# A change to a kernel

A Trainium2 kernel in Tile. Each change is traced through the code before it is run; then its result is given, and at the end why.

## The inputs

From the reference program:

~~~python
D_MODEL = 1024
BATCH = 1
SEQ = 512
DEPTH = 2
GRID_W = 64
CTX_LEN = 256
NORM_EPS = 1e-6
HEAD_DIM = 64
DIFF_HEADS = 4
DIFF_VDIM = 2 * HEAD_DIM
DIFF_WIDTH = DIFF_HEADS * DIFF_VDIM
DIFF_PROJ = 3 * DIFF_WIDTH
DIFF_SUBLN_EPS = 1e-5
Q_BLOCK = 128
ROPE_BASE = 10000.0
ROPE_AXIS_DIM = HEAD_DIM // 2
RWKV_HEADS = 8
RWKV_WIDTH = RWKV_HEADS * HEAD_DIM
DECAY_LORA = 64
ICLR_LORA = 64
GATE_LORA = 128
RWKV_PROJ = 3 * RWKV_WIDTH + DECAY_LORA + ICLR_LORA + GATE_LORA
RWKV_SPLITS = (RWKV_WIDTH, 2 * RWKV_WIDTH, 3 * RWKV_WIDTH, 3 * RWKV_WIDTH + DECAY_LORA, 3 * RWKV_WIDTH + DECAY_LORA + ICLR_LORA)
RWKV_GN_EPS = 64e-5
EVEN_PROJ = DIFF_PROJ + RWKV_PROJ
MIX_WIDTH = DIFF_WIDTH + RWKV_WIDTH
SSM_INNER = 2 * D_MODEL
SSM_HEAD_DIM = 64
SSM_HEADS = SSM_INNER // SSM_HEAD_DIM
SSM_GROUPS = 4
SSM_HEADS_PER_GROUP = SSM_HEADS // SSM_GROUPS
SSM_STATE = 128
SSM_CONV = 5
SSM_CHUNK = 128
SSM_CONV_CH = SSM_INNER + 2 * SSM_GROUPS * SSM_STATE
SSM_NORM_EPS = 1e-5
~~~

The reference program's inputs, by name, type and shape:

~~~text
x: float32 [1, 512, 1024]
c: float32 [1, 1024]
ctx: float32 [1, 256, 1024]
c_ctx: float32 [1024]
ada_w: float32 [2, 1024, 6144]
ada_b: float32 [2, 6144]
norm_mix: float32 [2, 1024]
norm_ffn: float32 [2, 1024]
ev_w_in: float32 [1, 1024, 3328]
ev_w_out: float32 [1, 1024, 1024]
diff_lambda: float32 [1, 4, 64]
diff_subln: float32 [1, 128]
rwkv_mu: float32 [1, 2, 1792]
rwkv_w0: float32 [1, 2, 512]
rwkv_w_up: float32 [1, 2, 64, 512]
rwkv_a0: float32 [1, 2, 512]
rwkv_a_up: float32 [1, 2, 64, 512]
rwkv_g_up: float32 [1, 128, 512]
rwkv_k_k: float32 [1, 512]
rwkv_k_a: float32 [1, 512]
rwkv_r_k: float32 [1, 8, 64]
rwkv_ln_w: float32 [1, 512]
rwkv_ln_b: float32 [1, 512]
ssm_w_in: float32 [1, 1024, 5184]
ssm_conv_w: float32 [1, 5, 3072]
ssm_conv_b: float32 [1, 3072]
ssm_dt_bias: float32 [1, 2, 32]
ssm_a_log: float32 [1, 2, 32]
ssm_d: float32 [1, 32]
ssm_norm_w: float32 [1, 2048]
ssm_w_out: float32 [1, 2048, 1024]
ffn_w_up: float32 [2, 1024, 5632]
ffn_conv_w: float32 [2, 3, 2816]
ffn_conv_b: float32 [2, 2816]
ffn_w_down: float32 [2, 2816, 1024]
final_norm: float32 [1024]
~~~

## The kernel

This version passes the check below. Parts that the changes do not touch are left out, as marked.

~~~python
import math
from contextlib import ExitStack
import numpy as np
import concourse.bass as bass
from concourse import mybir
F32 = mybir.dt.float32
F32R = mybir.dt.float32r
AF = mybir.ActivationFunctionType
ALU = mybir.AluOpType
AX = mybir.AxisListType
PSUM = bass.MemoryType.PSUM
DRAM = bass.MemoryType.DRAM
D = 1024
KD = 8
NCTX = 256
NLAT = 512
T = 768
EVEN = 3328
SSM_IN = 5184
HID = 2816
NH = 22
EPS = 1e-6
CDEC = math.exp(-0.5)
def param_layout():
    cols = {}
    n = 0
    for name, w in (
        ("ada_b", 96), ("norm_mix", 16), ("norm_ffn", 16), ("final_norm", 8),
        ("mu", 28), ("w0", 8), ("a0", 8), ("k_k", 4), ("k_a", 4), ("r_k", 4), ("ln_w", 4), ("ln_b", 4),
        ("subln", 1), ("lamv", 256), ("conv_w", 120), ("conv_b", 24), ("norm_w", 16), ("ffn_cw", 132),
        ("ffn_cb", 44), ("dt_bias", 1), ("a_log", 1), ("d", 16),
    ):
        cols[name] = (n, w)
        n += w
    return cols, n
PCOLS, NPAR = param_layout()
def const_layout():
    cols = {}
    n = 0
    for name, w in (("ident", 128), ("bd", 128), ("mask", 128), ("triu", 128), ("tril", 128), ("rc", 512), ("rs", 512)):
        cols[name] = (n, w)
        n += w
    return cols, n
CCOLS, NCST = const_layout()
def shape_constants():
    p = np.arange(128)
    c = np.zeros((128, NCST), np.float32)
    def put(name, v):
        o, w = CCOLS[name]
        c[:, o:o + w] = v
# ... lines 51 to 53 left out
    s = (p % 64)[:, None]
    put("mask", np.concatenate([s < t[None, :], s <= t[None, :]], axis=1))
    put("triu", p[:, None] <= p[None, :])
    put("tril", p[:, None] >= p[None, :])
    tok = np.arange(NLAT)
    inv = (np.float32(10000.0) ** (-np.arange(0, 32, 2, dtype=np.float32) / np.float32(32))).astype(np.float32)
    pos = np.stack([tok // 64, tok % 64]).astype(np.float32)
    axis = (p // 32) % 2
    ang = (pos[axis] * inv[p % 16][:, None]).astype(np.float32)
    sign = np.where(p % 32 < 16, -1.0, 1.0)[:, None]
    put("rc", np.cos(ang.astype(np.float64)))
    put("rs", sign * np.sin(ang.astype(np.float64)))
    return c
def host_layout(inp):
    f = {k: np.asarray(v) for k, v in inp.items()}
    par = np.zeros((128, NPAR), np.float32)
    def put(name, v):
        o, w = PCOLS[name]
        par[:, o:o + w] = v
    def cols(v):
        return np.ascontiguousarray(v).reshape(-1, 128).T
    for name, key in (
        ("ada_b", "ada_b"), ("norm_mix", "norm_mix"), ("norm_ffn", "norm_ffn"), ("final_norm", "final_norm"),
# ... lines 77 to 83 left out
    put("dt_bias", np.tile(f["ssm_dt_bias"].reshape(64), 2)[:, None])
    put("a_log", np.tile(f["ssm_a_log"].reshape(64), 2)[:, None])
    put("d", np.repeat(f["ssm_d"].reshape(16, 2), 64, axis=1).T)
    allx = np.concatenate([f["ctx"][0], f["x"][0]], axis=0)
    xT = np.ascontiguousarray(allx.reshape(T, KD, 128).transpose(2, 1, 0))
    cT = np.ascontiguousarray(np.stack([f["c"][0], f["c_ctx"]], axis=-1).reshape(KD, 128, 2).transpose(1, 0, 2))
    lora = np.concatenate([f["rwkv_w_up"][0], f["rwkv_a_up"][0]], axis=1).transpose(1, 0, 2)
    return {
        "xT": xT, "cT": cT, "par": par, "cst": shape_constants(),
        "ada_w": f["ada_w"], "ev_w_in": f["ev_w_in"][0], "ev_w_out": f["ev_w_out"][0],
# ... lines 94 to 97 left out
SEG_ALL = ((1, 0, NCTX), (0, NCTX, T))
SEG_LAT = ((0, 0, NLAT),)
def build(tc, a, out, dump=None, stop=None):
    nc = tc.nc
    V, S, G, PE, SY = nc.vector, nc.scalar, nc.gpsimd, nc.tensor, nc.sync
    if dump is None:
        def dump(name, ap):
            return None
    def act(o, i, func, bias=0.0, scale=1.0, **kw):
        S.activation(out=o, in_=i, func=func, bias=bias, scale=scale, **kw)
    def tt(o, x, y, op):
        V.tensor_tensor(out=o, in0=x, in1=y, op=op)
    def ts(o, x, s1, op0, s2=None, op1=None):
        if op1 is None:
            V.tensor_scalar(out=o, in0=x, scalar1=s1, scalar2=None, op0=op0)
        else:
            V.tensor_scalar(out=o, in0=x, scalar1=s1, scalar2=s2, op0=op0, op1=op1)
    def stt(o, x, s, y, op0, op1):
        V.scalar_tensor_tensor(out=o, in0=x, scalar=s, in1=y, op0=op0, op1=op1)
    def split(hi, lo, src):
        act(hi, src, AF.Copy)
        tt(lo, src, hi.bitcast(F32), ALU.subtract)
    MUL, ADD, SUB, MAX, MIN = ALU.mult, ALU.add, ALU.subtract, ALU.max, ALU.min
    with ExitStack() as es:
        cp = es.enter_context(tc.tile_pool(name="cp", bufs=1))
        wp = es.enter_context(tc.tile_pool(name="wp", bufs=3))
        pd = None
        wsp = None
        dr = es.enter_context(tc.tile_pool(name="dr", bufs=1, space=DRAM))
        par = cp.tile([128, NPAR], F32, name="par")
        cst = cp.tile([128, NCST - 1024], F32, name="cst")
        SY.dma_start(out=par, in_=a["par"])
        SY.dma_start(out=cst, in_=a["cst"][:, 0:NCST - 1024])
        def P(name, i=0, n=1):
            o, w = PCOLS[name]
            return par[:, o + i:o + i + n]
        def C(name):
            o, w = CCOLS[name]
            return cst[:, o:o + w]
        ident = C("ident")
        bd = C("bd")
        small = cp.tile([128, 16], F32, name="small")
        V.memset(small[:, 0:1], 1.0)
        ones = small[:, 0:1]
        mod = cp.tile([128, 2, 48, 2], F32, name="mod")
        am = cp.tile([128, 2, 2, 8, 2], F32, name="am")
        cs = cp.tile([128, KD, 32], F32, name="cs")
        V.memset(cs, 0.0)
        ct = cp.tile([128, KD, 2], F32, name="ct")
        SY.dma_start(out=ct, in_=a["cT"])
        act(cs[:, :, 0:2], ct, AF.Silu)
        def wload(src, k, m):
            w = wp.tile([128, 8, 128], F32, tag="ws", name="ws")
            SY.dma_start(out=w[:, 0:k, 0:m], in_=src.rearrange("(k p) m -> p k m", p=128))
            return w[:, 0:k, 0:m]
        def wsplit(src, k):
            w = wload(src, k, 128)
            hi = wsp.tile([128, 8, 128], F32R, tag="wh", name="wh")[:, 0:k, :]
            lo = wsp.tile([128, 8, 128], F32R, tag="wl", name="wl")[:, 0:k, :]
            split(hi, lo, w)
            return hi, lo
        def mm3(ps, whl, xhl, k0, nk, segs, first=True, last=True, xk0=0):
            wh, wl = whl
            xh, xl = xhl
            for k in range(nk):
                for j, (w, x) in enumerate(((wh, xh), (wh, xl), (wl, xh))):
                    for po, lo, hi in segs:
                        PE.matmul(ps[:, po:po + hi - lo], lhsT=w[:, k0 + k, :], rhs=x[:, xk0 + k, lo:hi],
                                  start=(first and k == 0 and j == 0), stop=(last and k == nk - 1 and j == 2))
        DSEG = ((256, 0, NCTX), (512, NCTX, T))
        LSEG = ((512, 0, NLAT),)
        LSEG_OFF = ((512, NCTX, T),)
        def dense_ps():
            return pd.tile([128, 1024], F32, tag="d", name="dps")
        def ada(layer, blocks, pool, tag="t", bufs=2):
            for b0 in range(blocks[0], blocks[1], 4):
                ps = pool.tile([128, 512], F32, tag=tag, name="adaps", bufs=bufs)
                for g in range(4):
                    b = b0 + g
                    w = wload(a["ada_w"][layer][:, b * 128:(b + 1) * 128], KD, 128)
                    for k in range(KD):
                        PE.matmul(ps[32 * g:32 * g + 32, 0:128], lhsT=cs[:, k, :], rhs=w[:, k, :],
                                  start=(k == 0), stop=(k == KD - 1))
                ev = wp.tile([128, 128], F32, tag="adaev", name="adaev", bufs=2)
                act(ev, ps[:, 0:128], AF.Copy)
                PE.transpose(ps[:, 128:256], ev, ident)
                tt(mod[:, layer, b0:b0 + 4, :],
                   ps[:, 128:256].rearrange("p (g c) -> p g c", g=4)[:, :, 0:2],
                   P("ada_b", layer * 48 + b0, 4).unsqueeze(2).to_broadcast([128, 4, 2]), ADD)
        def prep_am(layer, which, pname):
            stt(am[:, layer, which], mod[:, layer, 8 + 24 * which:16 + 24 * which, :], 1.0,
                P(pname, layer * 8, 8).unsqueeze(2).to_broadcast([128, 8, 2]), ADD, MUL)
        def rsqrt_small(v, n):
            w = wp.tile([128, 4, 48], F32, tag="rsq", name="rsq", bufs=2)
            r, t = w[:, 0, 0:n], w[:, 1, 0:n]
            act(r, v, AF.Sqrt)
            V.reciprocal(out=r, in_=r)
            tt(t, r, r, MUL)
            tt(t, t, v, MUL)
            ts(t, t, -0.5, MUL, 1.5, ADD)
            tt(r, r, t, MUL)
            return r
        def bcast_rows(ps, off, r, nt):
            for i in range(nt):
                PE.matmul(ps[:, off + i * 128:off + (i + 1) * 128], lhsT=r[:, i:i + 1].to_broadcast([128, 128]),
                          rhs=ident, start=True, stop=True)
        def bcast_heads(ps, off, r, nt):
            for i in range(nt):
                for e in range(2):
                    PE.matmul(ps[64 * e:64 * e + 64, off + i * 128:off + (i + 1) * 128],
                              lhsT=r[:, 2 * i + e:2 * i + e + 1].to_broadcast([128, 64]), rhs=ident, start=True, stop=True)
        def norm_rows(x, sqf, n, nk, col, scale, eps):
            nt = n // 128
            ps = dense_ps()
            for k in range(nk):
                sq = sqf(k)
                act(sq, x(k), AF.Square)
                for i in range(nt):
                    PE.matmul(ps[:, 16 * i:16 * i + 1], lhsT=sq[:, i * 128:(i + 1) * 128], rhs=col,
                              start=(k == 0 and i == 0), stop=(k == nk - 1 and i == nt - 1))
            v = wp.tile([128, 48], F32, tag="rsv", name="rsv", bufs=2)[:, 0:nt]
            ts(v, ps[:, 0:16 * nt].rearrange("p (i c) -> p i c", c=16)[:, :, 0], scale, MUL, eps, ADD)
            r = rsqrt_small(v, nt)
            bcast_rows(ps, 1024 - n, r, nt)
            return ps[:, 1024 - n:1024]
        def norm_mod(pool, x, h, layer, which, segs, n):
            rs = norm_rows(lambda k: x[:, k, :], lambda k: pool.tile([128, n], F32, tag="sq", name="sq", bufs=2),
                           n, KD, ones, 1.0 / D, EPS)
            hh, hl = h
            for k in range(KD):
                t = pool.tile([128, n], F32, tag="nt", name="nt", bufs=2)
                tt(t, x[:, k, :], rs, MUL)
                for c, lo, hi in segs:
                    act(t[:, lo:hi], t[:, lo:hi], AF.Identity, bias=mod[:, layer, 24 * which + k, c:c + 1],
                        scale=am[:, layer, which, k, c:c + 1])
                split(hh[:, k, :], hl[:, k, :], t)
        xspill = dr.tile([128, KD, T], F32, name="xspill")
        projd = dr.tile([4, 128, 4, T], F32, name="projd")
        attd = dr.tile([128, 4, T], F32, name="attd")
        rwd = dr.tile([128, 4, T], F32, name="rwd")
        with ExitStack() as e0:
            pr0 = e0.enter_context(tc.tile_pool(name="pr0", bufs=1))
            wa = pr0.tile([128, T], F32, name="wa")
            gs = pr0.tile([128, T], F32, name="gs")
            with ExitStack() as e1:
                pd = e1.enter_context(tc.tile_pool(name="pd", bufs=3, space=PSUM))
                wsp = e1.enter_context(tc.tile_pool(name="wsp", bufs=2))
                p0 = e1.enter_context(tc.tile_pool(name="p0", bufs=1))
                pp = e1.enter_context(tc.tile_pool(name="pp", bufs=2, space=PSUM))
                hh = p0.tile([128, KD, T], F32R, name="hh")
                hl = p0.tile([128, KD, T], F32R, name="hl")
                with tc.tile_pool(name="px", bufs=1) as px:
                    x = px.tile([128, KD, T], F32, name="x")
                    SY.dma_start(out=x, in_=a["xT"])
                    ada(0, (0, 16), pp)
                    prep_am(0, 0, "norm_mix")
                    norm_mod(px, x, (hh, hl), 0, 0, SEG_ALL, T)
# ... lines 255 to 257 left out
                if stop == "h0":
                    return
                hs = (hh, hl)
                p0 = e1.enter_context(tc.tile_pool(name="p0b", bufs=1))
                rot = p0.tile([128, 1024], F32, name="rot")
                SY.dma_start(out=rot, in_=a["cst"][:, NCST - 1024:NCST])
                NS = ((256, 0, 512), (512, 0, 256))
                lam = p0.tile([128, 8], F32, name="lam")
                lv = p0.tile([128, 2, 64], F32, name="lv")
                lsrc = P("lamv", 0, 256).rearrange("p (a b c) -> p a b c", a=2, b=2)
                tt(lv, lsrc[:, :, 0, :], lsrc[:, :, 1, :], MUL)
                V.reduce_sum(out=lam[:, 0:2], in_=lv, axis=AX.X)
                act(lam[:, 2:4], lam[:, 0:2], AF.Exp)
                tt(lam[:, 4:5], lam[:, 3:4], lam[:, 2:3], SUB)
                lam_init = 0.8 - 0.6 * math.exp(0.0)
                ts(lam[:, 5:6], lam[:, 4:5], -lam_init, ADD)
                nlam = lam[:, 5:6]
                subw = p0.tile([128, 1], F32, name="subw")
                ts(subw, P("subln"), 1.0 - lam_init, MUL)
                ot = p0.tile([128, 4, T], F32, name="ot")
                def proj0(m, base):
                    ps = dense_ps()
                    w = wsplit(a["ev_w_in"][:, base + m * 128:base + (m + 1) * 128], KD)
                    mm3(ps, w, hs, 0, KD, DSEG)
                    return ps
                def rope(ps, nm):
                    o = p0.tile([128, T], F32, tag=nm, name=nm, bufs=2)
                    act(o[:, 0:NCTX], ps[:, 256:512], AF.Copy)
                    sh = p0.tile([128, NLAT], F32, tag="rsh", name="rsh", bufs=1)
                    V.stream_shuffle(sh, ps[:, 512:1024], [(i + 16) % 32 for i in range(32)])
                    tt(o[:, NCTX:T], ps[:, 512:1024], rot[:, 0:512], MUL)
                    tt(sh, sh, rot[:, 512:1024], MUL)
                    tt(o[:, NCTX:T], o[:, NCTX:T], sh, ADD)
                    return o
                def tr_evac(src_cols, hi, lo):
                    n = len(src_cols)
                    ps = pp.tile([128, 512], F32, tag="t", name="tps", bufs=2)
                    for i, sc in enumerate(src_cols):
                        PE.transpose(ps[:, i * 128:(i + 1) * 128], sc, ident)
                    v = ps[:, 0:n * 128].rearrange("p (n c) -> p n c", c=128)
                    split(hi, lo, v)
                def softmax_units(qT, kT, q0, nq, nk, vbase, aTh, aTl):
                    st = p0.tile([128, 8], F32, tag="st", name="st", bufs=2)
                    pr = p0.tile([128, 2, T], F32, tag="pr", name="pr", bufs=1)
                    sps = [dense_ps(), dense_ps()]
                    for c in range(0, nk, 512):
                        w = min(nk - c, 512)
                        for m in range(2):
                            r = slice(64 * m, 64 * m + 64)
                            PE.matmul(sps[m][:, c:c + w], lhsT=qT[r, q0:q0 + 128], rhs=kT[r, c:c + w], start=True, stop=True)
                    for m in range(2):
                        V.reduce_max(out=st[:, m:m + 1], in_=sps[m][:, 0:nk], axis=AX.X)
                    ts(st[:, 2:4], st[:, 0:2], -0.125, MUL)
                    for m in range(2):
                        act(pr[:, m, 0:nk], sps[m][:, 0:nk], AF.Exp, bias=st[:, 2 + m:3 + m], scale=0.125,
                            accum_out=st[:, 4 + m:5 + m])
                    V.reciprocal(out=st[:, 6:8], in_=st[:, 4:6])
                    tt(st[:, 7:8], st[:, 7:8], nlam, MUL)
                    aa = p0.tile([128, T], F32, tag="aa", name="aa", bufs=2)
                    ts(aa[:, 0:nk], pr[:, 1, 0:nk], st[:, 7:8], MUL)
                    stt(aa[:, 0:nk], pr[:, 0, 0:nk], st[:, 6:7], aa[:, 0:nk], MUL, ADD)
                    for k0 in range(0, nk // 128, 4):
                        k1 = min(k0 + 4, nk // 128)
                        tr_evac([aa[:, kk * 128:(kk + 1) * 128] for kk in range(k0, k1)],
                                aTh[:, k0:k1, nq * 128:(nq + 1) * 128], aTl[:, k0:k1, nq * 128:(nq + 1) * 128])
                def attention(h, qT, kT, vT):
                    vh = p0.tile([128, 6, 128], F32R, tag="vh", name="vh", bufs=1)
                    vl = p0.tile([128, 6, 128], F32R, tag="vl", name="vl", bufs=1)
                    for k0, k1 in ((0, 4), (4, 6)):
                        tr_evac([vT[:, kk * 128:(kk + 1) * 128] for kk in range(k0, k1)], vh[:, k0:k1, :], vl[:, k0:k1, :])
                    for q0, nqt, nk, o0 in ((0, 2, 256, 0), (256, 4, T, 256)):
                        aTh = p0.tile([128, 6, 512], F32R, tag="aTh", name="aTh", bufs=1)
                        aTl = p0.tile([128, 6, 512], F32R, tag="aTl", name="aTl", bufs=1)
                        for qq in range(nqt):
                            softmax_units(qT, kT, q0 + qq * 128, qq, nk, 0, aTh, aTl)
                        po = pp.tile([128, 512], F32, tag="t", name="tps", bufs=2)
                        n = nqt * 128
                        for kk in range(nk // 128):
                            for j, (w, xx) in enumerate(((vh, aTh), (vh, aTl), (vl, aTh))):
                                PE.matmul(po[:, 0:n], lhsT=w[:, kk, :], rhs=xx[:, kk, 0:n],
                                          start=(kk == 0 and j == 0), stop=(kk == nk // 128 - 1 and j == 2))
                        act(ot[:, h, o0:o0 + n], po[:, 0:n], AF.Copy)
                for h in range(4):
                    ps = proj0(8 + h, 0)
                    vT = p0.tile([128, T], F32, tag="vT", name="vT", bufs=1)
                    act(vT, ps[:, 256:1024], AF.Copy)
                    kT = rope(proj0(4 + h, 0), "kT")
                    qT = rope(proj0(h, 0), "qT")
                    dump("q%d" % h, qT)
                    dump("k%d" % h, kT)
                    attention(h, qT, kT, vT)
                for h in range(4):
                    rs = norm_rows(lambda k: ot[:, h, :], lambda k: p0.tile([128, T], F32, tag="sqa", name="sqa", bufs=1),
# ... lines 351 to 354 left out
                muc = p0.tile([128, 14], F32, name="muc")
                tt(muc, P("mu", 0, 14), P("mu", 14, 14), ADD)
                ts(muc, muc, -1.0, MUL, 1.0, ADD)
                def tshift(j):
                    ps = proj0(j, 1536)
                    o = p0.tile([128, T], F32, tag="tsh", name="tsh", bufs=3)
                    act(o, ps[:, 256:1024], AF.Copy, scale=muc[:, j:j + 1])
                    for lo, hi in ((0, NCTX), (NCTX, T)):
                        stt(o[:, lo + 1:hi], ps[:, 256 + lo:256 + hi - 1], P("mu", j), o[:, lo + 1:hi], MUL, ADD)
                        stt(o[:, lo:hi - 1], ps[:, 256 + lo + 1:256 + hi], P("mu", 14 + j), o[:, lo:hi - 1], MUL, ADD)
                    return o
                o = tshift(12)
                act(wa[0:64, :], o[0:64, :], AF.Tanh)
                act(wa[64:128, :], o[64:128, :], AF.Copy)
                o = tshift(13)
                act(gs, o, AF.Tanh, scale=0.5)
                ts(gs, gs, 0.5, MUL, 0.5, ADD)
                for j in (4, 5, 6, 7, 0, 1, 2, 3, 8, 9, 10, 11):
# ... lines 373 to 375 left out
                    if q == 1:
                        kr = p0.tile([128, T], F32, tag="kr", name="kr", bufs=1)
                        act(kr, o, AF.Copy, scale=P("k_k", j % 4))
                        sq = p0.tile([128, T], F32, tag="sqa", name="sqa", bufs=1)
                        act(sq, kr, AF.Square)
                        ps = dense_ps()
                        for i in range(6):
                            PE.matmul(ps[:, 2 * i:2 * i + 2], lhsT=sq[:, i * 128:(i + 1) * 128], rhs=bd[:, ::64],
                                      start=(i == 0), stop=(i == 5))
                        v = wp.tile([128, 48], F32, tag="rsv", name="rsv", bufs=2)[:, 0:12]
# ... lines 386 to 390 left out
                if stop == "att":
                    dump("pb", projd)
                    return
            with ExitStack() as e2:
                pw = e2.enter_context(tc.tile_pool(name="pw", bufs=1))
                pq = e2.enter_context(tc.tile_pool(name="pq", bufs=2, space=PSUM))
                lora = pw.tile([128, 2, 512], F32, name="lora")
                SY.dma_start(out=lora, in_=a["lora"])
                gup = pw.tile([128, 512], F32, name="gup")
                SY.dma_start(out=gup, in_=a["g_up"])
                hb = pw.tile([128, 24], F32, name="hb")
# ... lines 402 to 405 left out
                bdr = pw.tile([128, 4, 128], F32, name="bdr")
                bdm = pw.tile([128, 128], F32, name="bdm")
# ... lines 408 to 410 left out
                rmask = pw.tile([128, 1024], F32, name="rmask")
# ... lines 412 to 414 left out
                HALF = ((0, slice(0, 64), slice(64, 128)), (1, slice(64, 128), slice(0, 64)))
                def load_slice(q, t0, nm):
                    t = pw.tile([128, 4, 256], F32, tag=nm, name=nm, bufs=1)
                    SY.dma_start(out=t, in_=projd[q, :, :, t0:t0 + 256])
                    return t
                state = [None, None]
                kds, yts = {}, {}
                first = {}
                for gi in range(3):
                    chunks = {}
                    mt = pw.tile([128, 32, 64], F32, tag="mt", name="mt", bufs=1)
                    for d in range(2):
# ... lines 427 to 434 left out
                        sg = pw.tile([128, 4, 256], F32, tag="sg", name="sg", bufs=1)
                        ta = pw.tile([128, 4, 256], F32, tag="ta", name="ta", bufs=1)
                        for m2 in range(2):
                            zp = pq.tile([128, 2, 256], F32, tag="za", name="za")
                            ap_ = pq.tile([128, 2, 256], F32, tag="za", name="za")
                            for mm in range(2):
                                m = 2 * m2 + mm
                                PE.matmul(zp[:, mm, :], lhsT=lora[0:64, d, m * 128:(m + 1) * 128], rhs=wv[0:64, :],
                                          start=True, stop=True)
                                PE.matmul(ap_[:, mm, :], lhsT=lora[64:128, d, m * 128:(m + 1) * 128], rhs=wv[64:128, :],
                                          start=True, stop=True)
                            for mm in range(2):
                                m = 2 * m2 + mm
                                act(sg[:, m, :], zp[:, mm, :], AF.Tanh, bias=hb[:, 4 * d + m:4 * d + m + 1], scale=0.5)
                                act(ta[:, m, :], ap_[:, mm, :], AF.Tanh, bias=hb[:, 8 + 4 * d + m:9 + 4 * d + m], scale=0.5)
                        sgf = sg.rearrange("p m t -> p (m t)")
                        ts(sgf, sgf, 0.5, MUL, 0.5, ADD)
                        V.tensor_tensor_scan(out=sgf, data0=rmask, data1=sgf, initial=0.0, op0=MUL, op1=ADD)
                        wx = pw.tile([128, 4, 4, 65], F32, tag="wx", name="wx", bufs=1)
                        V.memset(wx[:, :, :, 0:1], 1.0)
                        act(wx[:, :, :, 1:65], sg.rearrange("p m (c t) -> p m c t", t=64), AF.Exp, scale=-CDEC)
                        act(sg, sg, AF.Exp, scale=CDEC)
                        kd = pw.tile([128, 4, 256], F32, tag="kd", name="kd", bufs=1)
                        for m in range(4):
# ... lines 459 to 463 left out
                        if t0 not in kds:
                            kds[t0] = pw.tile([128, 4, 256], F32, tag="kds", name="kds", bufs=2)
# ... lines 466 to 468 left out
                        g1 = pw.tile([128, 4, 4, 2, 64], F32, tag="g1", name="g1", bufs=1)
                        for par_, own, oth in HALF:
                            for src, slot in ((ta, par_), (kd, 1 - par_)):
                                tt(g1[own, :, :, slot, :].rearrange("p m c t -> p (m c) t"),
                                   src[own].rearrange("p m (c t) -> p (m c) t", t=64),
                                   sg[own].rearrange("p m (c t) -> p (m c) t", t=64), MUL)
                        vs_ = load_slice(2, t0, "slv")
                        if d == 1:
                            vr = pw.tile([128, 4, 256], F32, tag="vr", name="vr", bufs=1)
                            act(vr, vs_[:, :, ::-1], AF.Copy)
                        else:
                            vr = vs_
                        for c in range(4):
                            ck = {}
                            chunks[d, c] = ck
                            cs_ = slice(c * 64, c * 64 + 64)
                            z = pw.tile([128, 4, 2, 128], F32, tag="z", name="z", bufs=8)
                            for par_, own, oth in HALF:
                                tt(z[own, :, par_, 0:64], kkv[own, :, cs_], wx[own, :, c, 0:64], MUL)
                                tt(z[own, :, par_, 64:128], rv[own, :, cs_], wx[own, :, c, 1:65], MUL)
                            wc = pw.tile([128, 4], F32, tag="wc", name="wc", bufs=8)
                            V.tensor_copy(wc, wx[:, :, c, 64])
                            ar = pw.tile([128, 4, 64], F32, tag="ar", name="ar", bufs=8)
                            gp = [pq.tile([128, 4, 128], F32, tag="g", name="g") for _ in range(2)]
                            for m in range(4):
                                for par_, own, oth in HALF:
                                    PE.matmul(gp[par_][:, m, :],
                                              lhsT=g1[own, m, c].rearrange("p s t -> p (s t)"),
                                              rhs=z[own, m, par_, :], start=True, stop=True)
                            u0 = d * 16 + c * 4
                            for par_, own, oth in HALF:
                                p_ = gp[par_]
                                tt(mt[own, u0:u0 + 4, :], p_[own, :, 0:64],
# ... lines 502 to 506 left out
                            kb = pw.tile([128, 4, 128], F32, tag="kb", name="kb", bufs=8)
                            tp = pq.tile([128, 4, 128], F32, tag="g", name="g")
# ... lines 509 to 511 left out
                            vv = pw.tile([128, 4, 2, 64], F32, tag="vv", name="vv", bufs=8)
                            ck.update(z=z, wc=wc, ar=ar, kb=kb, vv=vv, t0=t0)
                            if c % 2 == 1:
                                tp = pq.tile([128, 4, 128], F32, tag="g", name="g")
# ... lines 516 to 520 left out
                    dd = pw.tile([128, 32, 32], F32, tag="dd", name="dd", bufs=1)
                    dt_ = pw.tile([128, 32, 32], F32, tag="dt", name="dt", bufs=1)
                    xt = pw.tile([128, 32, 64], F32, tag="xt", name="xt", bufs=1)
# ... lines 524 to 534 left out
                    x1 = pw.tile([128, 32, 32], F32, tag="x1", name="x1", bufs=1)
# ... lines 536 to 541 left out
                    for st_ in range(2):
                        for u2 in range(2):
                            mp = pq.tile([128, 16, 32], F32, tag="g", name="g")
# ... lines 545 to 559 left out
                    for c in range(4):
                        for d in range(2):
# ... lines 562 to 572 left out
                            rp = pq.tile([128, 4, 64], F32, tag="c", name="c", bufs=3)
# ... lines 574 to 576 left out
                            rh = pw.tile([128, 4, 64], F32, tag="rh", name="rh", bufs=2)
                            act(rh, rp, AF.Copy)
                            yp = pq.tile([128, 4, 64], F32, tag="c", name="c", bufs=3)
# ... lines 580 to 583 left out
                            up = pq.tile([128, 4, 64], F32, tag="c", name="c", bufs=3)
# ... lines 585 to 589 left out
                            sp = pq.tile([128, 4, 64], F32, tag="c", name="c", bufs=3)
# ... lines 591 to 596 left out
                            nst = pw.tile([128, 4, 64], F32, tag="st%d" % d, name="st", bufs=2)
# ... lines 598 to 603 left out
                            if t0 not in yts:
                                yts[t0] = pw.tile([128, 4, 256], F32, tag="yt", name="yt", bufs=2)
# ... lines 606 to 613 left out
                    for t0 in ((0,), (), (256, 512))[gi]:
# ... lines 615 to 619 left out
                        for m2 in range(2):
                            ms = slice(2 * m2, 2 * m2 + 2)
                            ps = pq.tile([128, 2, 256], F32, tag="g", name="g")
# ... lines 623 to 625 left out
                            ps = pq.tile([128, 2, 256], F32, tag="g", name="g")
# ... lines 627 to 629 left out
                        sq = pw.tile([128, 4, 256], F32, tag="sg", name="sg", bufs=1)
                        act(sq, y, AF.Square)
                        ps = pq.tile([128, 512], F32, tag="g", name="g")
# ... lines 633 to 637 left out
                        v = wp.tile([128, 48], F32, tag="rsv", name="rsv", bufs=2)[:, 0:16]
                        ts(v, ps[:, 0:16], 1.0 / 64, MUL, 64e-5, ADD)
                        r = rsqrt_small(v, 16)
                        for m2 in range(2):
                            ms = slice(2 * m2, 2 * m2 + 2)
                            ps = pq.tile([128, 2, 256], F32, tag="g", name="g")
# ... lines 644 to 654 left out
                            ps = pq.tile([128, 2, 256], F32, tag="g", name="g")
# ... lines 656 to 665 left out
                if stop == "rwkv":
                    dump("rw", rwd)
                    dump("mod", mod)
                    return
        def residual(x, ps, layer, gidx, m, segs, off):
            for c, lo, hi in segs:
                stt(x[:, m, lo:hi], ps[:, off + lo:off + hi], mod[:, layer, gidx * 8 + m, c:c + 1], x[:, m, lo:hi], MUL, ADD)
        def ffn(layer, x, segs, n, msegs, pool):
            off = 1024 - n
            hh = pool.tile([128, KD, n], F32R, name="fhh")
            hl = pool.tile([128, KD, n], F32R, name="fhl")
# ... lines 677 to 679 left out
            def upj(col):
                ps = dense_ps()
                mm3(ps, wsplit(up[:, col * 128:(col + 1) * 128], KD), (hh, hl), 0, KD, msegs)
                return ps
            for j0, j1 in ((0, 8), (8, 16), (16, 22)):
                acts = []
                for j in range(j0, j1):
                    ps = upj(NH + j)
                    t = pool.tile([128, n], F32, tag="fg", name="fg", bufs=2)
# ... lines 689 to 696 left out
                    ah = pool.tile([128, n], F32R, tag="ah", name="ah", bufs=12)
                    al = pool.tile([128, n], F32R, tag="al", name="al", bufs=12)
# ... lines 699 to 707 left out
        def load_split(pool, dst, k, src, n):
            f = pool.tile([128, n], F32, tag="lsp", name="lsp", bufs=3)
            SY.dma_start(out=f, in_=src)
            split(dst[0][:, k, :], dst[1][:, k, :], f)
        with ExitStack() as e3:
            pxr = e3.enter_context(tc.tile_pool(name="pxr", bufs=1, side="right"))
            x = pxr.tile([128, KD, T], F32, name="x0")
            SY.dma_start(out=x, in_=a["xT"])
            with ExitStack() as e:
                pd = e.enter_context(tc.tile_pool(name="pd1", bufs=3, space=PSUM))
                wsp = e.enter_context(tc.tile_pool(name="wsp1", bufs=2))
                pm = e.enter_context(tc.tile_pool(name="pm", bufs=1))
                mix = (pm.tile([128, KD, T], F32R, name="mh"), pm.tile([128, KD, T], F32R, name="ml"))
# ... lines 721 to 727 left out
            with ExitStack() as e:
                pd = e.enter_context(tc.tile_pool(name="pd2", bufs=4, space=PSUM))
                wsp = e.enter_context(tc.tile_pool(name="wsp2", bufs=2))
                pf = e.enter_context(tc.tile_pool(name="pf", bufs=1))
# ... lines 732 to 735 left out
            gyd = dr.tile([16, 128, NLAT], F32, name="gyd")
            SY.dma_start(out=xspill, in_=x)
            with ExitStack() as e:
                pd = e.enter_context(tc.tile_pool(name="pd3", bufs=2, space=PSUM))
                ps_ = e.enter_context(tc.tile_pool(name="ps3", bufs=4, space=PSUM))
                wsp = e.enter_context(tc.tile_pool(name="wsp3", bufs=2))
                ph = e.enter_context(tc.tile_pool(name="ph", bufs=1))
                h1 = (ph.tile([128, KD, T], F32R, name="h1h"), ph.tile([128, KD, T], F32R, name="h1l"))
                with tc.tile_pool(name="pn", bufs=1) as pn:
                    norm_mod(pn, x, h1, 1, 0, SEG_ALL, T)
                e3.close()
                def sps(w=512):
                    return ps_.tile([128, 512], F32, tag="s", name="sps")[:, 0:w]
                def proj1(c0, msegs):
                    ps = dense_ps()
                    mm3(ps, wsplit(a["ssm_w_in"][:, c0:c0 + 128], KD), h1, 0, KD, msegs)
                    return ps
                pm = e.enter_context(tc.tile_pool(name="pm1", bufs=1))
                ch = pm.tile([128, NLAT], F32R, name="ch")
                eh = pm.tile([128, NLAT], F32R, name="eh")
                nbt = pm.tile([128, 4, 64], F32, name="nbt")
                wdt = pm.tile([128, 6, 64], F32, name="wdt")
                dec = pm.tile([128, 4, 64], F32, name="dec")
                i2 = pm.tile([128, 64], F32R, name="i2")
                idr = pm.tile([128, 128], F32R, name="idr")
                mneg = pm.tile([128, 2, 4, 128], F32R, name="mneg")
                tt(i2, ident[:, 0:64], ident[:, 64:128], ADD)
                act(idr, ident, AF.Copy)
                BIG = 2.0 ** 100
                for d, nm in ((0, "triu"), (1, "tril")):
                    ts(mneg[:, d], C(nm).unsqueeze(1).to_broadcast([128, 4, 128]), BIG, MUL, -BIG, ADD)
                R = slice(64, 128)
                RF, RB = slice(64, 96), slice(96, 128)
                with tc.tile_pool(name="pt", bufs=1) as pt:
                    def tl(nm):
                        return pt.tile([128, T], F32, name=nm)[R]
# ... lines 772 to 794 left out
                    na = pt.tile([128, 1], F32, name="na")
# ... lines 796 to 799 left out
                    rm = pt.tile([128, T], F32, name="rm")
# ... lines 801 to 805 left out
                    cum = pt.tile([128, T], F32, name="cum")
                    daf = pt.tile([128, T], F32, name="daf")
# ... lines 808 to 812 left out
                    wtt = pt.tile([128, T], F32, name="wtt")
# ... lines 814 to 818 left out
                    ec = pt.tile([128, NLAT], F32, name="ec")
                    act(ec[R], cl, AF.Exp)
                    for dst, src in ((ch, cl), (eh, ec[R])):
                        hi_ = pt.tile([128, NLAT], F32R, tag="hi_", name="hi_", bufs=1)
# ... lines 823 to 825 left out
                    et = pt.tile([128, 4], F32, name="et")
                    act(et[RF], ec[RF, 127::128], AF.Copy)
                    act(et[RB], ec[RB, 0::128], AF.Copy)
                    dg = pt.tile([128, 4, 64], F32, name="dg")
                    onm = pt.tile([128, 128], F32, name="onm")
# ... lines 831 to 844 left out
                pm = e.enter_context(tc.tile_pool(name="pm2", bufs=1))
                def conv1(ps, ci, segs, off, o):
                    n = o.shape[-1]
                    cw = [P("conv_w", i * 24 + ci) for i in range(5)]
                    act(o, ps[:, off:1024], AF.Identity, bias=P("conv_b", ci), scale=cw[2])
                    for _, lo, hi in segs:
                        for i in (0, 1, 3, 4):
                            s_ = i - 2
                            a0, a1 = lo + max(0, -s_), hi - max(0, s_)
                            stt(o[:, a0:a1], ps[:, off + a0 + s_:off + a1 + s_], cw[i], o[:, a0:a1], MUL, ADD)
                    act(o, o, AF.Silu)
                def to_tok(dst, src, nt):
                    for i0 in range(0, nt, 4):
                        i1 = min(nt, i0 + 4)
                        ps = sps()
                        for i in range(i0, i1):
                            PE.transpose(ps[:, (i - i0) * 128:(i - i0 + 1) * 128], src[:, i * 128:(i + 1) * 128], ident)
                        act(dst[:, i0:i1, :], ps[:, 0:(i1 - i0) * 128].rearrange("p (n c) -> p n c", c=128), AF.Copy)
                for g in range(4):
                    bf = pm.tile([128, T], F32, tag="bf", name="bf")
                    conv1(proj1(4096 + g * 128, DSEG), 16 + g, SEG_ALL, 256, bf)
                    bt = pm.tile([128, 6, 128], F32, tag="bt", name="bt")
                    to_tok(bt, bf, 6)
                    cf = pm.tile([128, NLAT], F32, tag="cf", name="cf", bufs=2)
                    conv1(proj1(4608 + g * 128, LSEG_OFF), 20 + g, SEG_LAT, 512, cf)
                    cb = pm.tile([128, NLAT], F32, tag="cb", name="cb")
# ... lines 871 to 875 left out
                    xt_ = pm.tile([128, 6, 512], F32, tag="xt", name="xt", bufs=2)
                    xf = []
                    for j in range(4):
                        o = pm.tile([128, T], F32, tag="xf", name="xf", bufs=4)
# ... lines 880 to 883 left out
                    for j in range(4):
                        o = pm.tile([128, NLAT], F32, tag="sz", name="sz", bufs=5)
# ... lines 886 to 889 left out
                    for d in range(2):
                        hs0 = slice(d * 32 + 8 * g, d * 32 + 8 * g + 8)
                        def xw_of(tt_):
                            xw = pm.tile([128, 512], F32, tag="xw", name="xw", bufs=2)
                            tt(xw.rearrange("p (h q) -> p h q", h=8), xt_[:, tt_, :].rearrange("p (h q) -> p h q", h=8),
                               wdt[:, tt_, hs0].unsqueeze(2).to_broadcast([128, 8, 64]), MUL)
                            return xw
# ... lines 897 to 900 left out
                        hc = pm.tile([128, 512], F32, tag="hst", name="hst", bufs=9)
                        act(hc, ps, AF.Copy)
                        hst[d][order[0]] = hc
                        for n_ in range(3):
# ... lines 905 to 907 left out
                            hn = pm.tile([128, 512], F32, tag="hst", name="hst", bufs=9)
# ... lines 909 to 914 left out
                    for j in range(4):
                        yb = ps_.tile([128, 512], F32, tag="y", name="y", bufs=1) if False else None
                        mms = []
                        for e_ in range(2):
                            hd = 8 * g + 2 * j + e_
                            ex = []
                            for d in range(2):
# ... lines 922 to 925 left out
                                x_ = pm.tile([128, 512], F32, tag="ex", name="ex", bufs=3)
# ... lines 927 to 930 left out
                            m_ = pm.tile([128, 512], F32, tag="m_", name="m_", bufs=2)
# ... lines 932 to 934 left out
                        t1 = pm.tile([128, 512], F32, tag="t1", name="t1", bufs=2)
                        t2 = pm.tile([128, 512], F32, tag="t2", name="t2", bufs=1)
                        for d, t_ in ((0, t1), (1, t2)):
                            ix = d * 32 + 8 * g + 2 * j
                            sel = pm.tile([128, 2, 64], F32R, tag="sel", name="sel", bufs=2)
# ... lines 940 to 957 left out
                        gt = pm.tile([128, 512], F32, tag="gy", name="gy", bufs=5)
# ... lines 959 to 961 left out
                    for j in range(4):
                        sq = pm.tile([128, 512], F32, tag="t2", name="t2", bufs=1)
# ... lines 964 to 967 left out
                    v = wp.tile([128, 48], F32, tag="rsv", name="rsv", bufs=2)[:, 0:4]
# ... lines 969 to 977 left out
        with ExitStack() as e3:
            pxr = e3.enter_context(tc.tile_pool(name="pxr1", bufs=1, side="right"))
            x = pxr.tile([128, KD, NLAT], F32, name="x1")
            SY.dma_start(out=x, in_=xspill[:, :, NCTX:T])
            with ExitStack() as e:
                pd = e.enter_context(tc.tile_pool(name="pd4", bufs=3, space=PSUM))
                wsp = e.enter_context(tc.tile_pool(name="wsp4", bufs=2))
                pm = e.enter_context(tc.tile_pool(name="pm4", bufs=1))
                mix = (pm.tile([128, 16, NLAT], F32R, name="mh1"), pm.tile([128, 16, NLAT], F32R, name="ml1"))
# ... lines 987 to 995 left out
            with ExitStack() as e:
                pd = e.enter_context(tc.tile_pool(name="pd5", bufs=4, space=PSUM))
                wsp = e.enter_context(tc.tile_pool(name="wsp5", bufs=2))
                pf = e.enter_context(tc.tile_pool(name="pf1", bufs=1))
                ffn(1, x, SEG_LAT, NLAT, LSEG, pf)
                rs = norm_rows(lambda k: x[:, k, :], lambda k: pf.tile([128, NLAT], F32, tag="sq", name="sq", bufs=2),
                               NLAT, KD, ones, 1.0 / D, EPS)
                for k in range(KD):
                    o = pf.tile([128, NLAT], F32, tag="nt", name="nt", bufs=2)
                    stt(o, x[:, k, :], P("final_norm", k), rs, MUL, MUL)
                    SY.dma_start(out=out[:, k, :], in_=o)
_OUT = (128, KD, NLAT)
def kernel(**inputs):
# ... lines 1009 to 1013 left out
    aps = {k[3:]: nc.dram_tensor(k, v.shape, mybir.dt.from_np(v.dtype), kind="ExternalInput").ap() for k, v in arrays.items()}
    out = nc.dram_tensor("out_0", _OUT, F32, kind="ExternalOutput").ap()
# ... lines 1016 to 1021 left out
~~~

## The check

Each version is built for the chip and then run in the instruction-level simulator with its race detector on. The run must end, and the outputs must be finite and agree with the reference within bounds. A version can fail by a data race, a semaphore race, a deadlock, NaN or inf, wrong values, a read of memory that it has not written, or a refusal by the build. The simulator fills memory that was never written with NaN and refuses most reads of bytes that still belong to an earlier tile. Tile gives a tile its slot at its first write; tiles of one tag take their slots in the order in which the code first writes them, while other ready work may be reordered; a deadlock over slots is found when the kernel is built.

## Change 1, to the kernel above

~~~diff
--- before.py
+++ after.py
@@ -117,6 +117,7 @@
     def split(hi, lo, src):
         act(hi, src, AF.Copy)
         tt(lo, src, hi.bitcast(F32), ALU.subtract)
+    HALF = ((0, slice(0, 64), slice(64, 128)), (1, slice(64, 128), slice(0, 64)))
     MUL, ADD, SUB, MAX, MIN = ALU.mult, ALU.add, ALU.subtract, ALU.max, ALU.min
     with ExitStack() as es:
         cp = es.enter_context(tc.tile_pool(name="cp", bufs=1))
@@ -169,7 +170,7 @@
         LSEG_OFF = ((512, NCTX, T),)
         def dense_ps():
             return pd.tile([128, 1024], F32, tag="d", name="dps")
-        def ada(layer, blocks, pool, tag="t", bufs=2):
+        def ada(layer, blocks, pool, tag="t", bufs=1):
             for b0 in range(blocks[0], blocks[1], 4):
                 ps = pool.tile([128, 512], F32, tag=tag, name="adaps", bufs=bufs)
                 for g in range(4):
@@ -240,7 +241,7 @@
             wa = pr0.tile([128, T], F32, name="wa")
             gs = pr0.tile([128, T], F32, name="gs")
             with ExitStack() as e1:
-                pd = e1.enter_context(tc.tile_pool(name="pd", bufs=3, space=PSUM))
+                pd = e1.enter_context(tc.tile_pool(name="pd", bufs=2, space=PSUM))
                 wsp = e1.enter_context(tc.tile_pool(name="wsp", bufs=2))
                 p0 = e1.enter_context(tc.tile_pool(name="p0", bufs=1))
                 pp = e1.enter_context(tc.tile_pool(name="pp", bufs=2, space=PSUM))
@@ -291,25 +292,44 @@
                     return o
                 def tr_evac(src_cols, hi, lo):
                     n = len(src_cols)
-                    ps = pp.tile([128, 512], F32, tag="t", name="tps", bufs=2)
+                    ps = pp.tile([128, 512], F32, tag="t", name="tps", bufs=1)
                     for i, sc in enumerate(src_cols):
                         PE.transpose(ps[:, i * 128:(i + 1) * 128], sc, ident)
                     v = ps[:, 0:n * 128].rearrange("p (n c) -> p n c", c=128)
                     split(hi, lo, v)
-                def softmax_units(qT, kT, q0, nq, nk, vbase, aTh, aTl):
+                def stack_q(qT):
+                    qs = [p0.tile([128, T], F32R, tag="qs%d" % m, name="qs") for m in range(2)]
+                    for m, own, oth in HALF:
+                        act(qs[m][own], qT[own], AF.Copy)
+                        tt(qs[m][oth], qT[own], qs[m][own].bitcast(F32), SUB)
+                    return qs
+                def stack_k(kT):
+                    ka = [p0.tile([128, T], F32R, tag="ka%d" % m, name="ka") for m in range(2)]
+                    kl = [p0.tile([128, T], F32R, tag="kl%d" % m, name="kl") for m in range(2)]
+                    for m, own, oth in HALF:
+                        act(ka[m][own], kT[own], AF.Copy)
+                        act(ka[m][oth], kT[own], AF.Copy)
+                        tt(kl[m][own], kT[own], ka[m][own].bitcast(F32), SUB)
+                        act(kl[m][oth], kl[m][own].bitcast(F32), AF.Copy)
+                    return ka, kl
+                def softmax_units(qs, ks, q0, nq, nk, vbase, aTh, aTl):
+                    ka, kl = ks
                     st = p0.tile([128, 8], F32, tag="st", name="st", bufs=2)
                     pr = p0.tile([128, 2, T], F32, tag="pr", name="pr", bufs=1)
-                    sps = [dense_ps(), dense_ps()]
-                    for c in range(0, nk, 512):
-                        w = min(nk - c, 512)
-                        for m in range(2):
-                            r = slice(64 * m, 64 * m + 64)
-                            PE.matmul(sps[m][:, c:c + w], lhsT=qT[r, q0:q0 + 128], rhs=kT[r, c:c + w], start=True, stop=True)
-                    for m in range(2):
-                        V.reduce_max(out=st[:, m:m + 1], in_=sps[m][:, 0:nk], axis=AX.X)
+                    s = pp.tile([128, 1536], F32, tag="s", name="s", bufs=1)
+                    for m, own, oth in HALF:
+                        off = m * nk
+                        c = 0
+                        while c < nk:
+                            w = min(nk - c, 512 - (off + c) % 512)
+                            o_ = s[:, off + c:off + c + w]
+                            PE.matmul(o_, lhsT=qs[m][:, q0:q0 + 128], rhs=ka[m][:, c:c + w], start=True, stop=False)
+                            PE.matmul(o_, lhsT=qs[m][:, q0:q0 + 128], rhs=kl[m][:, c:c + w], start=False, stop=True)
+                            c += w
+                    V.reduce_max(out=st[:, 0:2], in_=s[:, 0:2 * nk].rearrange("p (m k) -> p m k", m=2), axis=AX.X)
                     ts(st[:, 2:4], st[:, 0:2], -0.125, MUL)
                     for m in range(2):
-                        act(pr[:, m, 0:nk], sps[m][:, 0:nk], AF.Exp, bias=st[:, 2 + m:3 + m], scale=0.125,
+                        act(pr[:, m, 0:nk], s[:, m * nk:(m + 1) * nk], AF.Exp, bias=st[:, 2 + m:3 + m], scale=0.125,
                             accum_out=st[:, 4 + m:5 + m])
                     V.reciprocal(out=st[:, 6:8], in_=st[:, 4:6])
                     tt(st[:, 7:8], st[:, 7:8], nlam, MUL)
@@ -320,7 +340,7 @@
                         k1 = min(k0 + 4, nk // 128)
                         tr_evac([aa[:, kk * 128:(kk + 1) * 128] for kk in range(k0, k1)],
                                 aTh[:, k0:k1, nq * 128:(nq + 1) * 128], aTl[:, k0:k1, nq * 128:(nq + 1) * 128])
-                def attention(h, qT, kT, vT):
+                def attention(h, qs, ks, vT):
                     vh = p0.tile([128, 6, 128], F32R, tag="vh", name="vh", bufs=1)
                     vl = p0.tile([128, 6, 128], F32R, tag="vl", name="vl", bufs=1)
                     for k0, k1 in ((0, 4), (4, 6)):
@@ -329,8 +349,8 @@
                         aTh = p0.tile([128, 6, 512], F32R, tag="aTh", name="aTh", bufs=1)
                         aTl = p0.tile([128, 6, 512], F32R, tag="aTl", name="aTl", bufs=1)
                         for qq in range(nqt):
-                            softmax_units(qT, kT, q0 + qq * 128, qq, nk, 0, aTh, aTl)
-                        po = pp.tile([128, 512], F32, tag="t", name="tps", bufs=2)
+                            softmax_units(qs, ks, q0 + qq * 128, qq, nk, 0, aTh, aTl)
+                        po = pp.tile([128, 512], F32, tag="t", name="tps", bufs=1)
                         n = nqt * 128
                         for kk in range(nk // 128):
                             for j, (w, xx) in enumerate(((vh, aTh), (vh, aTl), (vl, aTh))):
@@ -345,7 +365,7 @@
                     qT = rope(proj0(h, 0), "qT")
                     dump("q%d" % h, qT)
                     dump("k%d" % h, kT)
-                    attention(h, qT, kT, vT)
+                    attention(h, stack_q(qT), stack_k(kT), vT)
                 for h in range(4):
                     rs = norm_rows(lambda k: ot[:, h, :], lambda k: p0.tile([128, T], F32, tag="sqa", name="sqa", bufs=1),
                                    T, 1, ones, 1.0 / 128, 1e-5)
@@ -412,7 +432,6 @@
                 V.memset(rmask, 1.0)
                 V.memset(rmask.rearrange("p (c t) -> p c t", t=64)[:, :, 0:1], 0.0)
                 mask = C("mask")
-                HALF = ((0, slice(0, 64), slice(64, 128)), (1, slice(64, 128), slice(0, 64)))
                 def load_slice(q, t0, nm):
                     t = pw.tile([128, 4, 256], F32, tag=nm, name=nm, bufs=1)
                     SY.dma_start(out=t, in_=projd[q, :, :, t0:t0 + 256])
~~~

### Trace

1. The hunks, in order.
- `HALF` is defined at the top of `build`; the copy inside `e2` is deleted in the last hunk.
- `ada` default `bufs=2` becomes 1: PSUM tag "t" in `pp`.
- `pd` goes from `bufs=3` to 2: tag "d", [128,1024] fp32, 2 banks per slot.
- `tr_evac`: tag "t", bufs=1.
- New `stack_q`, `stack_k`: six [128,768] F32R tiles in `p0` (pool "p0b"), tags qs0/1, ka0/1, kl0/1, bufs=1 from the pool.
- `softmax_units`: the two `dense_ps()` become one tile `s` [128,1536], tag "s" in `pp`; matmul pairs with K=128 and F32R operands; one 3-D `reduce_max`.
- `attention`: new arguments; `po` uses tag "t" with bufs=1.
- The call becomes `attention(h, stack_q(qT), stack_k(kT), vT)`.

2. Names. `SUB` is bound one line after `HALF`, before any nested function runs. The RWKV loops read `HALF` with the same value. Closed.

3. Does PSUM fit? Before: pd 3×2 = 6 banks, "t" 2×1 = 2, total 8. After: pd 2×2 = 4, "t" 1, "s" 1536×4 = 6144 bytes = 3 banks. Total 8 of 8. All three printed uses of tag "t" in `pp` now carry bufs=1. Later `ada` calls are not printed; no claim rests on them.

4. Can "t" with one slot deadlock? `tr_evac` fills `ps`, `split` reads it, then the slot frees. `po` is first written after the four `softmax_units` calls, and it reads only `vh`, `vl`, `aTh`, `aTl`, which earlier "t" tiles already produced. `act(ot[:, h, o0:o0 + n], po[:, 0:n], AF.Copy)` frees it. In `ada`, each `b0` trip ends with the `tt` into `mod`, which needs no later tile. No tile waits on a successor of its own tag.

5. Can "d" with two slots deadlock? Per head, three `proj0` tiles are made: v, k, q. The third can take the slot of the first once `act(vT, ps[:, 256:1024], AF.Copy)` has run. `vT` has bufs=1 and is freed by the previous head's transposes, which use "t" only. `kT` and `qT` have two slots and now free after `stack_*`. Attention no longer takes a "d" tile, so the chain has no cycle. `norm_rows` and `tshift` each hold one tile.

6. Is SBUF near the limit? The skill page SBUF — State Buffer gives about 208 KiB usable per partition on trn2. The new tiles add 6×3072 = 18432 bytes, so the printed tiles live during "p0b" are summed per partition.
- NPAR = 828, so `par` is 3312→3328. `cst` 640×4 = 2560; `small` 64; `mod` 768; `am` 256; `cs` 1024; `ct` 64. Sum 8064.
- `wp`: ws 3×4096 = 12288, adaev 1024, rsq 2×768 = 1536, rsv 384. Sum 15232.
- `pr0` 6144; `wsp` 4×4096 = 16384; `hh`+`hl` 49152.
- "p0b" before: rot 4096, lam 32, lv 512, subw 32, ot 12288, kT 6144, qT 6144, rsh 2048, st 64, pr 6144, aa 6144, vh+vl 6144, aTh+aTl 24576, vT 3072, sqa 3072, muc 64, tsh 9216, kr 3072. Sum 92864.
- Total before 187840; after 206272. The margin is about 6,500 bytes, above 5 KiB. Lines 351-354 and 386-390 are left out and could hold further tiles; two more [128,768] tiles (6144) would still fit. `px` closes before "p0b" opens.

7. The chunk loop, nk=256. m=0: off=0, w=min(256,512)=256, columns 0:256, bank 0. m=1: off=256, w=256, columns 256:512, also bank 0. Does the second `start=True` spoil the first group? The skill page PSUM — Partial Sum Buffer says a first matmul clears the written-bits of the bank and leaves the data. The m=0 pair (`start=True`, then `start=False, stop=True`) is issued whole before it, and matmuls start and complete in program order. Columns 0:256 keep their sum.

8. nk=768. m=0: c=0, w=512 (bank 0); c=512, w=256, columns 512:768 (bank 1). m=1: off=768, w=min(768, 512−256)=256, columns 768:1024 (bank 1); c=256, w=512, columns 1024:1536 (bank 2). No output crosses a bank, and no two groups interleave. All 1536 columns are written before `reduce_max` reads `s[:, 0:2 * nk]` as [128,2,nk] into `st[:, 0:2]`. All matmuls use the full 128 rows, so the row-tile bank conflict does not arise. The Exp reads span banks, which trn2 allows in one instruction; reads by VectorE and ScalarE are on one tile and the Exp depends on `st[:, 2:4]`.

9. Arithmetic. For map m, `qs[m][own]` = q_hi and `qs[m][oth]` = q − q_hi. `ka[m]` holds k_hi on both halves; `kl[m]` holds k_lo on both halves. The first matmul contracts 128 rows: q_hi·k_hi + q_lo·k_hi. The second adds q_hi·k_lo + q_lo·k_lo. The sum is q·k over rows 64m..64m+63, the same product as `lhsT=qT[r, ...]`, `rhs=kT[r, ...]` before. Scale 0.125 and bias are unchanged.

10. Who writes each byte first? `qs[m]`: `act` writes own, `tt` writes oth. `ka[m]`: two `act` calls cover both halves. `kl[m]`: `tt` writes own, then `act(kl[m][oth], kl[m][own].bitcast(F32), AF.Copy)`. All 128 partitions and 768 columns are written, from `qT` and `kT`, which `rope` fills over 0:256 and 256:768. With one slot each, head h+1's stacks wait for head h's last score matmul, which needs only the "s" slot and earlier work.

11. Are the partition-shifted operands legal? In `tt(qs[m][oth], qT[own], qs[m][own].bitcast(F32), SUB)` both SBUF inputs start at partition 0 (m=0) or 64 (m=1). The skill page VectorE: DVE Perf Modes has the compiler refuse, and the chip risk a hang on, inputs that start apart; these start together. Only the output starts at the other half, 64 partitions away. `act(ka[m][oth], kT[own], AF.Copy)` shifts likewise on ScalarE. Each operand takes its partitions from its own dim 0. On a limit for an output start that differs from the input start, the Trainium skill does not say, so this point stays open. Writers of the F32R tiles output F32R, and readers bitcast to F32 as in `split`.

12. Ordering of the new neighbours. `tt` reads the half that `act` wrote and writes the other half of the same tile; `kl[m][oth]` reads what VectorE wrote. These are ordinary tile dependencies that Tile turns into waits. The removed block held no manual semaphores.

13. Weighing. PSUM fits exactly, no slot cycle appears, groups do not interleave, and the product is the same. The remaining risks are build refusals: SBUF at 206272 of about 212992 bytes with some lines unprinted, and the cross-half writes. The riskiest new access is the second group in a shared bank of `s`, closed by `start=False, stop=True` ending each pair before the next `start=True`. The forecast is a pass, with a refusal for space as the next most likely outcome.

Verdict before the run: it passes the check (chance of passing: 66 in 100).

### Result

The version passed the check.

## Why change 1 passed

A near version failed with a data race:

~~~text
PsumBankConflict: PSUM bank conflict (core 0): PE WRITE(s_643) and the earlier PE WRITE(s_643) both use PSUM bank 5, partitions 0-31, and nothing orders them: the earlier instruction is PE instruction #375 and engine PE is only synchronized with PE instructions through #360. PSUM collision: two Tensor Engine matmuls from different row tiles (stationary operands at SBUF partitions 0 and 64, tiling mode 64x128) write the same PSUM bank quadrant (partitions 0-127 and 0-127) without ordering. The PE array runs different row tiles of one tiling mode concurrently; on trn2 this is NRT error 1004 (PSUM_COLLISION) at 4 or more fp32 columns per matmul and silently wrong sums at 1-2 columns.
[cut]
~~~

From that version to this one:

~~~diff
--- before.py
+++ after.py
@@ -306,9 +306,10 @@
                 def stack_k(kT):
                     ka = [p0.tile([128, T], F32R, tag="ka%d" % m, name="ka") for m in range(2)]
-                    kl = p0.tile([128, T], F32R, tag="kl", name="kl")
+                    kl = [p0.tile([128, T], F32R, tag="kl%d" % m, name="kl") for m in range(2)]
                     for m, own, oth in HALF:
                         act(ka[m][own], kT[own], AF.Copy)
                         act(ka[m][oth], kT[own], AF.Copy)
-                        tt(kl[own], kT[own], ka[m][own].bitcast(F32), SUB)
+                        tt(kl[m][own], kT[own], ka[m][own].bitcast(F32), SUB)
+                        act(kl[m][oth], kl[m][own].bitcast(F32), AF.Copy)
                     return ka, kl
                 def softmax_units(qs, ks, q0, nq, nk, vbase, aTh, aTl):
@@ -324,5 +325,5 @@
                             o_ = s[:, off + c:off + c + w]
                             PE.matmul(o_, lhsT=qs[m][:, q0:q0 + 128], rhs=ka[m][:, c:c + w], start=True, stop=False)
-                            PE.matmul(o_, lhsT=qs[m][own, q0:q0 + 128], rhs=kl[own, c:c + w], start=False, stop=True)
+                            PE.matmul(o_, lhsT=qs[m][:, q0:q0 + 128], rhs=kl[m][:, c:c + w], start=False, stop=True)
                             c += w
                     V.reduce_max(out=st[:, 0:2], in_=s[:, 0:2 * nk].rearrange("p (m k) -> p m k", m=2), axis=AX.X)
~~~

The weak place is the new tile `s`, where both maps share a bank: columns 0:256 and 256:512 for nk=256, and columns 512:768 and 768:1024 for nk=768. The old code used the same 64-row operands, `lhsT=qT[r, q0:q0 + 128]`, but each map had its own tile in `sps = [dense_ps(), dense_ps()]`, so within one `softmax_units` call the two row tiles never shared a bank.

The Trainium skill, page PSUM — Partial Sum Buffer, states that different row tiles may not access one bank at the same time, and that software must order them. The message states the same rule.

The near version closed each group with `lhsT=qs[m][own, q0:q0 + 128], rhs=kl[own, c:c + w]`, 64 rows starting at partition 0 or 64. This matches the message's "stationary operands at SBUF partitions 0 and 64, tiling mode 64x128" on `s_643`, bank 5. The closing matmuls are the only 64-row writes into `s`, so the pair is a closing matmul of m=0 and one of m=1.

The passing version adds `act(kl[m][oth], kl[m][own].bitcast(F32), AF.Copy)` and reads `qs[m][:, q0:q0 + 128]` and `kl[m][:, c:c + w]`. Every matmul into `s` then spans 128 rows, and no row tiling remains. The extra term q_lo·k_lo keeps the product q·k. The cross-half writes were not run on a chip.

The trace in hindsight. The forecast was right. Step 8 decided it: "All matmuls use the full 128 rows, so the row-tile bank conflict does not arise." Step 6 miscounts NPAR: the widths in `param_layout` sum to 811, not 828, so `par` is 3244→3264 bytes, the total after the change is 206208 (not the 206272 that step 13 repeats) and the margin is about 6,600; the conclusion stands. Step 4 says four `softmax_units` calls come before `po`, which holds for nk=768 only; for nk=256 there are two. Step 13 found the right place, the shared bank of `s`, but closed it on the order of `start` and `stop`; the near version kept those flags and still collided, so the 128-row operands are the guard. Step 6 rested partly on left-out lines inside the scope of "p0b", and step 3 left the unprinted `ada` calls aside. The result settles that SBUF fits and that the build and simulator accept the cross-half writes left open in step 11; their behaviour on the chip is not run.

To carry over. When a change merges two PSUM tiles into one so that their outputs share a bank, check the partition range of each matmul's stationary operand: 64-row operands at partitions 0 and 64 are different row tiles and, in one tiling mode, collide when they write the same PSUM bank quadrant unless something orders them.
